# Transformer block: HGRN and mLSTM mixers, gated FFN, per-layer embedding

A Trainium2 kernel in Tile, and a series of changes to it. Each change is traced through the code, then its result is given.

The kernel runs one transformer block over 1024 tokens in four stages: `mixers`, `out_proj`, `ffn_up` and `ffn_down`. Dense projections go through `mm3`, which takes each fp32 operand already split into a high and a low part and accumulates three TensorE products in a PSUM bank. ScalarE and VectorE evacuate the banks, GpSimd takes powers and some sums and differences, and the SP and ACT queues load inputs and move intermediates between SBUF and DRAM tiles such as `g.hv_d`, `g.x1_d` and `g.pp_d`. Two of the pools that live through all stages hold tag `big`, with 4 slots for split activations, and tag `m`, with 16 slots for `mix`, `x1T` and scratch tiles. Dependencies tracked per tile and the slot counts of each tag order the work.

## The inputs

The reference program's inputs, by name, type and shape:

~~~text
x: float32 [1, 1024, 1024]
p: float32 [1, 1, 1024, 256]
w_in: float32 [1, 1024, 3592]
b_in: float32 [1, 3592]
hg_lb_logits: float32 [2, 512]
ml_conv_w: float32 [1, 4, 512]
ml_conv_b: float32 [1, 512]
hg_norm_g: float32 [1, 512]
ml_norm_g: float32 [1, 512]
w_out: float32 [1, 1024, 1024]
ln1_g: float32 [1, 1024]
ln1_b: float32 [1, 1024]
w_ffn_gate: float32 [1, 1024, 2816]
w_ffn_up: float32 [1, 1024, 2816]
w_ffn_down: float32 [1, 2816, 1024]
ln2_g: float32 [1, 1024]
ln2_b: float32 [1, 1024]
ple_w_proj: float32 [1, 256, 1024]
ple_w_gate: float32 [1, 1024, 1024]
ple_b_gate: float32 [1, 1024]
~~~

## The kernel

This version passes the check below.

~~~python
from contextlib import ExitStack
import numpy as np
import concourse.bass as bass
import concourse.tile as tile
from concourse import mybir
from concourse._compat import with_exitstack
F32 = mybir.dt.float32
F32R = mybir.dt.float32r
U8 = mybir.dt.uint8
AF = mybir.ActivationFunctionType
OP = mybir.AluOpType
AX = mybir.AxisListType
PSUM = bass.MemoryType.PSUM
DRAM = bass.MemoryType.DRAM
P = 128
S = 1024
D = 1024
NC = 8
KT = 8
DFF = 2816
NF = DFF // P
HB = 512
LEVELS = (1, 2, 4, 8, 16, 32, 64)
ALPHA = 2.0 ** 0.25
LN_EPS = 1e-5
RMS_EPS = 1e-6
NEG = -1e30
class Ctx:
    pass
@with_exitstack
def block_kernel(ctx, tc, a, out):
    g = Ctx()
    g.tc, g.nc, g.a, g.out = tc, tc.nc, a, out
    nc = tc.nc
    g.act, g.dve, g.pool, g.pe, g.sp = nc.scalar, nc.vector, nc.gpsimd, nc.tensor, nc.sync
    consts = ctx.enter_context(tc.tile_pool(name="consts", bufs=1))
    dram = ctx.enter_context(tc.tile_pool(name="dram", bufs=1, space=DRAM))
    xt = ctx.enter_context(tc.tile_pool(name="xt", bufs=4))
    mp = ctx.enter_context(tc.tile_pool(name="mp", bufs=16))
    g.hv_d = dram.tile([NC, P, 512], F32, name="hv_d")
    g.mv_d = dram.tile([NC, P, 512], F32, name="mv_d")
    g.mq_d = dram.tile([NC, P, 4, P], F32, name="mq_d")
    g.x1_d = dram.tile([NC, P, D], F32, name="x1_d")
    g.pp_d = dram.tile([NC, P, D], F32, name="pp_d")
    g.h_d = dram.tile([NF, P, S], F32, name="h_d")
    def const(name, p_=consts):
        t = p_.tile(list(a[name].shape), F32, name="c_" + name, bufs=1)
        g.sp.dma_start(t, a[name])
        return t
    def big(name):
        return xt.tile([P, KT, HB], F32R, tag="big", bufs=4, name=name)
    def mtile(name):
        return mp.tile([P, HB], F32, tag="m", bufs=16, name=name)
    def split(hi, lo, raw):
        g.act.copy(hi, raw)
        g.dve.tensor_sub(lo, raw, hi.bitcast(F32))
    def mm3(acc, lhs, rhs, first, last):
        (lh, ll), (rh, rl) = lhs, rhs
        g.pe.matmul(acc, lh, rh, start=first, stop=False)
        g.pe.matmul(acc, lh, rl, start=False, stop=False)
        g.pe.matmul(acc, ll, rh, start=False, stop=last)
    def weights(pool_, width, nraw, nhl):
        def wtile(src, n=1024):
            raw = pool_.tile([P, width], F32, name="wraw", bufs=nraw)
            g.sp.dma_start(raw[:, :n], src)
            hl = pool_.tile([P, 2, width], F32R, name="whl", bufs=nhl)
            hi, lo = hl[:, 0], hl[:, 1]
            split(hi[:, :n], lo[:, :n], raw[:, :n])
            return hi, lo
        return wtile
    def bcast(nm, p_, n=D):
        t = p_.tile([P, n], F32, name="b_" + nm, bufs=1)
        g.sp.dma_start(t, bass.AP(tensor=a[nm].tensor, offset=a[nm].offset, ap=[[0, P], [1, n]]))
        return t
    g.const, g.big, g.mtile, g.split, g.mm3, g.weights, g.bcast = const, big, mtile, split, mm3, weights, bcast
    g.ident = const("ident")
    g.ln1c = const("ln1c")
    g.m8 = consts.tile([P, 8], F32)
    g.dve.memset(g.m8, -0.5)
    def ln_rows(y, p_):
        st = p_.tile([P, 2, 6], F32, name="st6")
        for s in range(2):
            g.dve.bn_stats(st[:, s], y[:, s * HB:(s + 1) * HB])
        mv = p_.tile([P, 2], F32, name="mvs")
        g.dve.bn_aggr(mv, st)
        ve = p_.tile([P, 1], F32, name="ve")
        g.dve.tensor_scalar(ve, mv[:, 1:2], LN_EPS, None, op0=OP.add)
        rs = p_.tile([P, 1], F32, name="rsd")
        g.pool.tensor_tensor(rs, ve, g.m8[:, :1], op=OP.pow)
        g.dve.tensor_scalar(y, y, mv[:, 0:1], rs, op0=OP.subtract, op1=OP.mult)
    g.ln_rows = ln_rows
    g.mix = {}
    with tc.tile_pool(reuse_waits="tile", name="wp", bufs=3) as wp:
        g.wp = wp
        g.wtile = weights(wp, 1056, 2, 3)
        with ExitStack() as es:
            mixers(g, es)
        with ExitStack() as es:
            out_proj(g, es)
    with ExitStack() as es:
        ffn_up(g, es)
    with ExitStack() as es:
        ffn_down(g, es)
def mixers(g, es):
    a, act, dve, pool, pe, sp = g.a, g.act, g.dve, g.pool, g.pe, g.sp
    wtile, mm3, split, mtile = g.wtile, g.mm3, g.split, g.mtile
    ident = g.ident
    kc = es.enter_context(g.tc.tile_pool(reuse_waits="tile", name="kc", bufs=1))
    mx = es.enter_context(g.tc.tile_pool(reuse_waits="tile", name="mx", bufs=2))
    ps = es.enter_context(g.tc.tile_pool(reuse_waits="tile", name="psA", bufs=1, space=PSUM))
    def bank(tag, shape, name):
        return ps.tile(shape, F32, tag=tag, bufs={"ft": 2, "gt": 1, "hg": 3, "ml": 2}[tag], name=name)
    xh, xl = [], []
    for b in range(2):
        xh.append(g.big("xh"))
        xl.append(g.big("xl"))
    def load_x(k):
        for b in range(2):
            raw = mtile("xraw")
            act.dma_start(raw, a["xT"][:, k, b * HB:(b + 1) * HB])
            split(xh[b][:, k], xl[b][:, k], raw)
    mvg = [wtile(a["wt0"][:, kk], 1056) for kk in range(2)]
    gts = kc.tile([P, NC, 8], F32)
    accs = [bank(("ft", "ft", "gt", "hg", "hg", "hg", "ml", "ml")[t], [P, 512], f"tok{t}") for t in range(NC)]
    def xs(t, k):
        tt = slice((t % 4) * P, (t % 4 + 1) * P)
        return xh[t // 4][:, k, tt], xl[t // 4][:, k, tt]
    def ws(hl, k, n):
        return tuple(w[:, (k % 4) * n:(k % 4 + 1) * n] for w in hl[k // 4])
    for k in range(KT):
        load_x(k)
        for t in range(NC):
            mm3(accs[t][:, :264], xs(t, k), ws(mvg, k, 264), k == 0, k == KT - 1)
    btok = kc.tile([P, 520], F32)
    def load_btok(off, n):
        src = a["btok"]
        sp.dma_start(btok[:, :n], bass.AP(tensor=src.tensor, offset=src.offset + off, ap=[[0, P], [1, n]]))
    load_btok(0, 520)
    fbias = g.const("fbias", kc)
    lbl = g.const("lbl", kc)
    convw = g.const("convw", kc)
    convb = g.const("convb", kc)
    normg = g.const("normg", kc)
    causal = g.const("causal", kc)
    eye4 = g.const("eye4", kc)
    def stage(nm):
        return mx.tile([P, HB], F32, name="st", bufs=2)
    def put_tok(c, acc, off, n, dst):
        vs = stage("vs")
        dve.tensor_add(vs[:, :n], acc[:, :n], btok[:, off:off + n])
        if n == 264:
            dve.tensor_copy(gts[:, c], vs[:, 256:264])
        act.dma_start(dst, vs[:, 0:256])
    for t in range(NC):
        put_tok(t, accs[t], 0, 264, g.mv_d[t, :, 0:256])
    def tok_group(nm, off, dst, d0):
        hl = [wtile(a[nm][:, kk], 1024) for kk in range(2)]
        for t in range(NC):
            acc = bank("ft", [P, 512], "ft")
            for k in range(KT):
                mm3(acc[:, :256], xs(t, k), ws(hl, k, 256), k == 0, k == KT - 1)
            put_tok(t, acc, off, 256, dst[t, :, d0:d0 + 256])
    def f_tile(i, evac, tag="ft"):
        hi, lo = (t[:, :1024].rearrange("p (k f) -> p k f", k=KT) for t in wtile(a["wf"][i]))
        for b in range(2):
            acc = bank(tag, [P, 512], tag)
            for k in range(KT):
                mm3(acc, (hi[:, k], lo[:, k]), (xh[b][:, k], xl[b][:, k]), k == 0, k == KT - 1)
            evac(b, acc)
    tok_group("wt1", 264, g.mv_d, 256)
    sm = {}
    for nm in ("ab", "en", "u1", "cr", "lf", "ig"):
        sm[nm] = kc.tile([P, NC, 4], F32, name="gp_" + nm)
    z = gts[:, :, 4:8]
    ab, en, u1, cr = sm["ab"], sm["en"], sm["u1"], sm["cr"]
    dve.scalar_tensor_tensor(ab, z, -1.0, z, op0=OP.mult, op1=OP.max)
    act.activation(en, ab, AF.Exp, scale=-1.0)
    dve.tensor_scalar(u1, en, 1.0, None, op0=OP.add)
    act.activation(ab, u1, AF.Ln)
    dve.scalar_tensor_tensor(cr, u1, -1.0, en, op0=OP.add, op1=OP.subtract)
    dve.reciprocal(u1, u1)
    dve.tensor_mul(cr, cr, u1)
    dve.tensor_sub(ab, ab, cr)
    dve.scalar_tensor_tensor(sm["lf"], z, 0.0, ab, op0=OP.min, op1=OP.subtract)
    dve.tensor_copy(sm["ig"], gts[:, :, 0:4])
    nfb = kc.tile([P, 4], F32)
    dve.tensor_scalar(nfb, fbias[:, 0:4], -1.0, None, op0=OP.mult)
    lb = kc.tile([P, 4], F32)
    omlb = kc.tile([P, 4], F32)
    le = kc.tile([P, 4, 2], F32)
    lm = kc.tile([P, 4], F32)
    dve.tensor_max(lm, lbl[:, :, 0], lbl[:, :, 1])
    for r in range(2):
        dve.tensor_sub(le[:, :, r], lbl[:, :, r], lm)
    act.activation(le, le, AF.Exp)
    dve.tensor_add(lm, le[:, :, 0], le[:, :, 1])
    dve.reciprocal(lm, lm)
    dve.tensor_mul(lb, le[:, :, 0], lm)
    dve.tensor_mul(omlb, le[:, :, 1], lm)
    up = kc.tile([P, 3 + HB], F32, name="upad")
    for j in range(4):
        def conv_evac(b, acc):
            if b == 0:
                dve.memset(up[:, 0:3], 0.0)
            else:
                dve.tensor_copy(up[:, 0:3], up[:, HB:HB + 3])
            act.activation(up[:, 3:3 + HB], acc, AF.Identity, bias=fbias[:, 8 + j:9 + j], scale=1.0)
            r = stage("st")
            dve.tensor_scalar(r, up[:, 0:HB], convw[:, j, 0:1], convb[:, j:j + 1], op0=OP.mult, op1=OP.add)
            for k in range(1, 4):
                dve.scalar_tensor_tensor(r, up[:, k:k + HB], convw[:, j, k:k + 1], r,
                                         op0=OP.mult, op1=OP.add)
            act.activation(r, r, AF.Silu)
            act.dma_start(g.mq_d[4 * b:4 * b + 4, :, j].rearrange("c p t -> p c t"),
                          r.rearrange("p (c t) -> p c t", c=4))
        f_tile(8 + j, conv_evac)
    def staged(nm, n=512):
        t = g.wp.tile([P, 1056], F32, name="wraw", bufs=2)
        sp.dma_start(t[:, :n], a[nm].rearrange("p h t -> p (h t)"))
        return t[:, :n].rearrange("p (h t) -> p h t", t=P)
    sel = kc.tile([P, 2, P], F32R)
    selr = staged("sel")
    dve.tensor_copy(sel, selr[:, 0:2])
    lhsD = [kc.tile([P, P], F32R, name=f"lhsD{i}") for i in range(2)]
    wrow = [kc.tile([P, P], F32R, name=f"wrow{i}") for i in range(2)]
    for i in range(2):
        dve.tensor_copy(lhsD[i], selr[:, 2])
        dve.tensor_copy(wrow[i], selr[:, 3])
    ind = staged("ind")
    rhsD = [kc.tile([P, 4, P], F32R, name="rhsD0")] * 2
    dve.tensor_copy(rhsD[0], ind)
    rcol = [kc.tile([64, P], F32, name=f"rcol{i}") for i in range(2)]
    for i in range(2):
        dve.memset(rcol[i], 0.0)
    lvl = kc.tile([P, 7, 256], U8)
    for l0, l1 in ((0, 4), (4, 7)):
        n = (l1 - l0) * 256
        raw = g.wp.tile([P, 1056], F32, name="wraw", bufs=2)
        rv = raw[:, :n].rearrange("p (l t) -> p l t", t=256)
        sp.dma_start(rv, a["lvl"][:, l0:l1])
        dve.tensor_copy(lvl[:, l0:l1], rv)
    ones_row = kc.tile([4, P], F32)
    dve.memset(ones_row, 1.0)
    Cst = kc.tile([P, 2, 129], F32)
    dve.memset(Cst, 0.0)
    mst = [kc.tile([4, 1], F32, name=f"mst{i}") for i in range(2)]
    dve.memset(mst[0], 0.0)
    mixT = g.mix
    for k in (4, 5, 6, 7, 0, 1, 2, 3):
        for b in range(2):
            mixT[k, b] = mtile(f"mix{k}")
    def rms(tag, views, scale_r):
        sq = mx.tile([P, 4, P], F32, name="sq", bufs=1)
        for sl, v in views:
            act.activation(sq[:, sl], v, AF.Square)
        ss = mx.tile([P, 4], F32, name="ss" + tag)
        dve.tensor_reduce(ss, sq, axis=AX.X, op=OP.add)
        if scale_r is not None:
            dve.tensor_mul(ss, ss, scale_r)
            dve.tensor_mul(ss, ss, scale_r)
        dve.tensor_scalar(ss, ss, 1.0 / P, RMS_EPS, op0=OP.mult, op1=OP.add)
        rs = mx.tile([P, 4], F32, name="rs" + tag)
        pool.tensor_tensor(rs, ss, g.m8[:, :4], op=OP.pow)
        if scale_r is not None:
            dve.tensor_mul(rs, rs, scale_r)
        on = mx.tile([P, 4, P], F32, name="on" + tag, bufs=1)
        for sl, v in views:
            n = len(range(4)[sl])
            dve.tensor_mul(on[:, sl], v, rs[:, sl][:, :, None].to_broadcast([P, n, P]))
        return on
    def mlstm(c):
        i = c % 2
        qk = mx.tile([P, 4, P], F32, name="mqk")
        sp.dma_start(qk, g.mq_d[c])
        v = mx.tile([P, 4, 129], F32, name="mv")
        sp.dma_start(v[:, :, 0:P], g.mv_d[c].rearrange("p (h d) -> p h d", h=4))
        dve.memset(v[:, :, P:P + 1], 1.0)
        pg = bank("ml", [P, 2, P], "pg")
        pe.transpose(pg[0:4, 0], sm["ig"][:, c], ident)
        pe.transpose(pg[0:4, 1], sm["lf"][:, c], ident)
        mprev, mnew = mst[i], mst[1 - i]
        def row(nm, dt=F32, bufs=1):
            return mx.tile([4, P], dt, name=nm, bufs=bufs)
        gg = row("g")
        dve.tensor_tensor_scan(gg, ones_row, pg[0:4, 1], 0.0, op0=OP.mult, op1=OP.add)
        ar = row("ar")
        dve.tensor_sub(ar, pg[0:4, 0], gg)
        M = row("M")
        dve.tensor_tensor_scan(M, ar, ar, mprev, op0=OP.max, op1=OP.max)
        dve.tensor_add(mnew, gg[:, P - 1:P], M[:, P - 1:P])
        nme = mx.tile([4, 1], F32, name="nme")
        dve.tensor_scalar(nme, M[:, P - 1:P], -1.0, None, op0=OP.mult)
        mt = row("mt")
        dve.tensor_add(mt, gg, M)
        act.activation(rcol[i][32:36], mt, AF.Exp, scale=-1.0)
        act.activation(rcol[i][0:4], ar, AF.Exp, bias=nme, scale=1.0)
        wi = row("wi")
        act.activation(wi, M, AF.Exp, bias=mprev, scale=-1.0)
        mh = row("mh", F32R)
        dve.tensor_scalar(mh, M, -1.0, None, op0=OP.mult)
        ml = row("ml")
        dve.scalar_tensor_tensor(ml, M, -1.0, mh.bitcast(F32), op0=OP.mult, op1=OP.subtract)
        eb = eye4[0:4, :, None].to_broadcast([4, 4, P])
        dve.tensor_mul(rhsD[i][0:4], mh.bitcast(F32)[:, None, :].to_broadcast([4, 4, P]), eb)
        dve.tensor_mul(rhsD[i][32:36], ml[:, None, :].to_broadcast([4, 4, P]), eb)
        ah = row("ah", F32R)
        dve.tensor_copy(ah, ar)
        dve.tensor_copy(lhsD[i][64:68], ah.bitcast(F32))
        dve.tensor_sub(lhsD[i][96:100], ar, ah.bitcast(F32))
        wh = row("wh", F32R)
        dve.tensor_copy(wh, wi)
        dve.tensor_copy(wrow[i][0:4], wh.bitcast(F32))
        dve.tensor_sub(wrow[i][32:36], wi, wh.bitcast(F32))
        pc = bank("ml", [P, 64], "pc")
        pe.transpose(pc, rcol[i], ident[0:64, 0:64])
        cols = mx.tile([P, 64], F32, name="cols")
        act.copy(cols, pc)
        pw = bank("ml", [P, 2, P], "pw")
        for p in range(2):
            pe.matmul(pw[:, p], sel[:, p], wrow[i], start=True, stop=True)
        qw = mx.tile([P, 2, P], F32, name="qw", bufs=1)
        dve.scalar_tensor_tensor(qw, qk[:, 0:2], 0.125, pw, op0=OP.mult, op1=OP.mult)
        wold = mx.tile([P, 2], F32, name="wold")
        dve.tensor_copy(wold, pw[:, :, P - 1])
        pd = bank("ml", [P, 4, P], "pd")
        pe.matmul(pd, lhsD[i], rhsD[i], start=True, stop=True)
        E = mx.tile([P, 4, P], F32, name="E")
        dve.tensor_tensor(E, pd, causal[:, None, :].to_broadcast([P, 4, P]), op=OP.min)
        act.activation(E, E, AF.Exp)
        for q in range(2):
            pr = slice(64 * q, 64 * q + 64)
            pq = bank("ml", [P, 2, P], "pq")
            for p in range(2):
                pe.matmul(pq[:, p], qk[pr, 2 + p], qk[pr, p], start=True, stop=True)
            Eq = E[:, q::2]
            dve.scalar_tensor_tensor(Eq, pq, 0.125, Eq, op0=OP.mult, op1=OP.mult)
        pk = bank("ml", [P, 2, P], "pk")
        for p in range(2):
            pe.transpose(pk[:, p], qk[:, 2 + p], ident)
        kws = mx.tile([P, 4, 64], F32, name="kws", bufs=1)
        dve.tensor_mul(kws, pk.rearrange("p a (b d) -> p (a b) d", b=2),
                       cols[:, 0:4, None].to_broadcast([P, 4, 64]))
        views = []
        den = mx.tile([P, 4], F32, name="den")
        for q in range(2):
            pr = slice(64 * q, 64 * q + 64)
            pn = bank("ml", [P, 2, 129], "pn")
            for p in range(2):
                pe.matmul(pn[:, p], E[:, 2 * p + q], v[:, 2 * p + q], start=True, stop=c == 0)
                if c:
                    pe.matmul(pn[:, p], qw[pr, p], Cst[pr, p], start=False, stop=True)
            dn = den[:, q::2]
            dve.tensor_max(dn, pn[:, :, P], cols[:, 32 + q:36:2])
            dve.scalar_tensor_tensor(dn, pn[:, :, P], -1.0, dn, op0=OP.mult, op1=OP.max)
            views.append((slice(q, 4, 2), pn[:, :, 0:P]))
        dve.reciprocal(den, den)
        if c < NC - 1:
            pst = bank("ml", [P, 2, 129], "pst")
            for h in range(4):
                pe.matmul(pst[64 * (h % 2):64 * (h % 2) + 64, h // 2], kws[:, h], v[:, h], start=True, stop=True)
            for p in range(2):
                dve.scalar_tensor_tensor(Cst[:, p], Cst[:, p], wold[:, p:p + 1], pst[:, p], op0=OP.mult, op1=OP.add)
        on = rms("m", views, den)
        pt = bank("ml", [P, 4, P], "pt")
        for h in range(4):
            pe.transpose(pt[:, h], on[:, h], ident)
        tt = slice((c % 4) * P, (c % 4 + 1) * P)
        for h in range(4):
            act.copy(mixT[4 + h, c // 4][:, tt], pt[:, h])
    for c in range(NC):
        mlstm(c)
    def hf_tile(h):
        r = []
        def evac(b, acc):
            f = mx.tile([P, HB], F32, name="f")
            k = mx.tile([P, HB], F32, name="k", bufs=3)
            act.activation(f, acc, AF.Sigmoid, bias=fbias[:, h:h + 1], scale=1.0)
            act.activation(k, acc, AF.Sigmoid, bias=nfb[:, h:h + 1], scale=-1.0)
            dve.tensor_scalar(f, f, omlb[:, h:h + 1], lb[:, h:h + 1], op0=OP.mult, op1=OP.add)
            dve.tensor_scalar(k, k, omlb[:, h:h + 1], None, op0=OP.mult)
            r.append((f, k))
        f_tile(h, evac)
        return r
    def hq_tile(h):
        r = []
        def evac(b, acc):
            q = mx.tile([P, HB], F32, name="q", bufs=3)
            act.activation(q, acc, AF.Silu, bias=fbias[:, 4 + h:5 + h], scale=1.0)
            r.append(q)
        f_tile(4 + h, evac)
        return r
    state = {}
    def hgrn(h, b, q, k, f):
        v = mx.tile([P, 4, P], F32, name="hv")
        sp.dma_start(v, g.hv_d[4 * b:4 * b + 4, :, h * P:(h + 1) * P].rearrange("c p d -> p c d"))
        q, k, f = (t.rearrange("p (c t) -> p c t", c=4) for t in (q, k, f))
        A = mx.tile([P, 4, P], F32, name="A")
        pd = bank("hg", [P, 4, P], "sc")
        for c in range(4):
            pe.matmul(pd[:, c], k[:, c], q[:, c], start=True, stop=True)
        dve.tensor_mul(A, pd, ident[:, None, :].to_broadcast([P, 4, P]))
        dve.tensor_mul(q, q, f)
        tot = f.rearrange("p c t -> p (c t)")
        for li, L in enumerate(LEVELS):
            pd = bank("hg", [P, 4, P], "sc")
            n = 2 * L
            if L == 64:
                for c in range(4):
                    pe.matmul(pd[0:64, c, 0:64], k[:, c, 0:64], q[:, c, 64:128], start=True, stop=True)
                act.copy(A[0:64, :, 64:128], pd[0:64, :, 0:64])
            else:
                for c in range(4):
                    pe.matmul(pd[:, c], k[:, c], q[:, c], start=True, stop=True)
                vw = lambda t: t.rearrange("p h (b n) -> p (h b) n", n=n)[:, :, L:n]
                dve.copy_predicated(vw(A), lvl[:, li].rearrange("p (b l) -> p b l", l=L), vw(pd))
            nb = 256 // L
            tv = tot.rearrange("p (b two) -> p b two", two=2)
            qv = q.rearrange("p h (b n) -> p (h b) n", n=n)[:, :, L:n]
            kv = k.rearrange("p h (b n) -> p (h b) n", n=n)[:, :, 0:L]
            dve.tensor_mul(qv, qv, tv[:, :, 0:1].to_broadcast([P, nb, L]))
            dve.tensor_mul(kv, kv, tv[:, :, 1:2].to_broadcast([P, nb, L]))
            nt = mx.tile([P, nb], F32, name=f"tot{L}", bufs=1 if L < 64 else 2)
            dve.tensor_mul(nt, tv[:, :, 0], tv[:, :, 1])
            tot = nt
        pk = bank("hg", [P, 4, P], "pkt")
        for c in range(4):
            pe.transpose(pk[:, c], k[:, c], ident)
        kt = mx.tile([P, 4, P], F32, name="kt", bufs=1)
        act.copy(kt, pk)
        pst = bank("hg", [P, 4, P], "hst")
        for c in range(4):
            pe.matmul(pst[:, c], kt[:, c], v[:, c], start=True, stop=True)
        Sn = mx.tile([P, 4, P], F32, name="Sn", bufs=2)
        for c in range(4):
            prev = Sn[:, c - 1] if c else state.get(h)
            if prev is None:
                dve.tensor_copy(Sn[:, c], pst[:, c])
            else:
                dve.scalar_tensor_tensor(Sn[:, c], prev, tot[:, c:c + 1], pst[:, c], op0=OP.mult, op1=OP.add)
        po = bank("hg", [P, 4, P], "po")
        for c in range(4):
            prev = Sn[:, c - 1] if c else state.get(h)
            pe.matmul(po[:, c], A[:, c], v[:, c], start=True, stop=prev is None)
            if prev is not None:
                pe.matmul(po[:, c], q[:, c], prev, start=False, stop=True)
        state[h] = Sn[:, 3]
        on = rms("h", [(slice(0, 4), po)], None)
        pt = bank("hg", [P, 4, P], "pt")
        for c in range(4):
            pe.transpose(pt[:, c], on[:, c], ident)
        act.copy(mixT[h, b], pt.rearrange("p c t -> p (c t)"))
    def head(h):
        fk = hf_tile(h)
        qs = hq_tile(h)
        for b in range(2):
            hgrn(h, b, qs[b], fk[b][1], fk[b][0])
    load_btok(520, 512)
    for hp in range(2):
        tok_group(f"wt{2 + hp}", 256 * hp, g.hv_d, 256 * hp)
        head(2 * hp)
        head(2 * hp + 1)
    for s in range(2):
        pw = wtile(a["wpp"][s])
        for b in range(2):
            ph, pl = (t[:, :1024].rearrange("p (k t) -> p k t", k=2) for t in wtile(a["pT"][b]))
            for t in range(4):
                tt = slice(t * P, (t + 1) * P)
                pp = bank("gt", [P, 512], "pp")
                for k in range(2):
                    ks = slice(k * HB, (k + 1) * HB)
                    mm3(pp, (ph[:, k, tt], pl[:, k, tt]), tuple(w[:, ks] for w in pw), k == 0, k == 1)
                r = stage("ppo")
                act.copy(r, pp)
                act.dma_start(g.pp_d[4 * b + t, :, s * HB:(s + 1) * HB], r)
    for j in (4, 5, 6, 7, 0, 1, 2, 3):
        def gate_evac(b, acc):
            r = stage("st")
            act.activation(r, acc, AF.Silu if j < 4 else AF.Sigmoid, bias=fbias[:, 12 + j:13 + j], scale=1.0)
            m = mixT[j, b]
            dve.scalar_tensor_tensor(m, m, normg[:, j:j + 1], r, op0=OP.mult, op1=OP.mult)
        f_tile(12 + j, gate_evac, "gt")
KORD = (4, 5, 6, 7, 0, 1, 2, 3)
def out_proj(g, es):
    a, act, dve, pool, pe, sp = g.a, g.act, g.dve, g.pool, g.pe, g.sp
    wtile, mm3, split = g.wtile, g.mm3, g.split
    lnp = es.enter_context(g.tc.tile_pool(reuse_waits="tile", name="lnp", bufs=2))
    ps = es.enter_context(g.tc.tile_pool(reuse_waits="tile", name="psB", bufs=1, space=PSUM))
    g.x1T = {}
    def acc_bank(name):
        return ps.tile([P, 512], F32, tag="wo", bufs=6, name=name)
    mixhl = []
    for b in range(2):
        mixhl.append((g.big("mixh"), g.big("mixl")))
        for k in KORD:
            split(mixhl[b][0][:, k], mixhl[b][1][:, k], g.mix[k, b])
    def w_out(b):
        mh, ml = mixhl[b]
        ys = [lnp.tile([P, D], F32, name="y", bufs=4) for _ in range(4)]
        for t in range(4):
            act.dma_start(ys[t], a["x"][(4 * b + t) * P:(4 * b + t + 1) * P])
        for s in range(2):
            accs = [acc_bank(f"wo{t}") for t in range(4)]
            for i, k in enumerate(KORD):
                if i % 2 == 0:
                    hi, lo = wtile(a["wo"][s, k // 2])
                ks = slice((k % 2) * HB, (k % 2 + 1) * HB)
                for t in range(4):
                    tt = slice(t * P, (t + 1) * P)
                    mm3(accs[t], (mh[:, k, tt], ml[:, k, tt]), (hi[:, ks], lo[:, ks]), i == 0, i == KT - 1)
            for t in range(4):
                hs = slice(s * HB, (s + 1) * HB)
                dve.scalar_tensor_tensor(ys[t][:, hs], ys[t][:, hs], ALPHA, accs[t], op0=OP.mult, op1=OP.add)
        for t in range(4):
            g.ln_rows(ys[t], lnp)
        for k in range(KT):
            pt = ps.tile([P, 4, P], F32, tag="pt", bufs=2, name="pt")
            for t in range(4):
                pe.transpose(pt[:, t], ys[t][:, k * P:(k + 1) * P], g.ident)
            g.x1T[k, b] = g.mtile(f"x1T{k}")
            act.activation(g.x1T[k, b], pt.rearrange("p c t -> p (c t)"), AF.Identity,
                           bias=g.ln1c[:, 1, k:k + 1], scale=g.ln1c[:, 0, k:k + 1])
        for t in range(4):
            act.dma_start(g.x1_d[4 * b + t], ys[t])
    w_out(0)
    g.XA = x_combo(g, g.big("XA"), [(0, 0)], dve, g.mtile)
    g.XB = x_combo(g, g.big("XB"), [(0, 0), ((4, 0), OP.add)], dve, g.mtile)
    w_out(1)
def x_combo(g, t, terms, eng, tmp):
    for k in range(4):
        k0, b0 = terms[0]
        raw = g.x1T[k0 + k, b0]
        if len(terms) > 1:
            (k1, b1), op = terms[1]
            raw = tmp("xs")
            eng.tensor_tensor(raw, g.x1T[k0 + k, b0], g.x1T[k1 + k, b1], op=op)
        g.split(t[:, k], t[:, 4 + k], raw)
    return t
def ffn_up(g, es):
    a, act, dve, pool, pe, sp = g.a, g.act, g.dve, g.pool, g.pe, g.sp
    cb = es.enter_context(g.tc.tile_pool(reuse_waits="tile", name="cb", bufs=3))
    fs = es.enter_context(g.tc.tile_pool(reuse_waits="tile", name="fs", bufs=3))
    fw = es.enter_context(g.tc.tile_pool(reuse_waits="tile", name="fw", bufs=4))
    ps = es.enter_context(g.tc.tile_pool(reuse_waits="tile", name="psC", bufs=2, space=PSUM))
    def summed(name):
        return fw.tile([P, HB], F32, tag="ws", bufs=3, name=name)
    combo = lambda t, terms, eng: x_combo(g, t, terms, eng, summed)
    def cbt(name):
        return cb.tile([P, KT, HB], F32R, tag="cb", bufs=3, name=name)
    ADD, SUB = OP.add, OP.subtract
    XA, XB = g.XA, g.XB
    XD = combo(g.big("XD"), [(0, 1), ((4, 1), ADD)], dve)
    XC = combo(g.big("XC"), [(4, 1)], dve)
    XE = combo(cbt("XE"), [(0, 0), ((4, 1), ADD)], pool)
    XF = combo(cbt("XF"), [(0, 1), ((0, 0), SUB)], dve)
    XG = combo(cbt("XG"), [(4, 0), ((4, 1), SUB)], pool)
    def product(name, wa, wb, op, xc):
        raw = wa
        if wb is not None:
            raw = summed("wsum")
            dve.tensor_tensor(raw, wa, wb, op=op)
        hi = fw.tile([P, 4, P], F32R, name="fhi", bufs=8)
        lo = fw.tile([P, 4, P], F32R, name="flo", bufs=8)
        g.split(hi.rearrange("p k f -> p (k f)"), lo.rearrange("p k f -> p (k f)"), raw)
        acc = ps.tile([P, HB], F32, tag="q", bufs=8, name=name)
        for k in range(4):
            g.mm3(acc, (hi[:, k], lo[:, k]), (xc[:, k], xc[:, 4 + k]), k == 0, k == 3)
        return acc
    def keep(acc, name):
        t = fs.tile([P, HB], F32, tag="S", bufs=3, name=name)
        act.copy(t, acc)
        return t
    for f in range(NF):
        G = fw.tile([P, 1024], F32, name="wG", bufs=2)
        sp.dma_start(G, a["wg"][f])
        U = fw.tile([P, 1024], F32, name="wU", bufs=2)
        sp.dma_start(U, a["wu"][f])
        g0, g1, u0, u1 = G[:, 0:HB], G[:, HB:], U[:, 0:HB], U[:, HB:]
        s3 = keep(product("m3", u0, u1, SUB, XA), "s3")
        m5 = product("m5", u1, None, None, XB)
        c12 = g.mtile("c12")
        dve.tensor_add(c12, m5, s3)
        s2 = keep(product("m2", g0, None, None, XD), "s2")
        d = g.mtile("d")
        pool.tensor_sub(d, s3, s2)
        m4 = product("m4", g1, g0, SUB, XC)
        c21 = g.mtile("c21")
        dve.tensor_add(c21, m4, s2)
        sil1 = g.mtile("sil1")
        act.activation(sil1, c21, AF.Silu)
        s1 = keep(product("m1", g0, u1, ADD, XE), "s1")
        pool.tensor_add(d, d, s1)
        w = g.mtile("w")
        pool.tensor_sub(w, c21, c12)
        dve.tensor_add(w, w, d)
        m6 = product("m6", g0, u0, ADD, XF)
        h1 = g.mtile("h1")
        dve.tensor_add(h1, m6, d)
        dve.tensor_mul(h1, h1, sil1)
        act.dma_start(g.h_d[f, :, HB:], h1)
        m7 = product("m7", g1, u1, ADD, XG)
        sil0 = g.mtile("sil0")
        dve.tensor_add(sil0, m7, w)
        act.activation(sil0, sil0, AF.Silu)
        dve.tensor_mul(sil0, sil0, c12)
        act.dma_start(g.h_d[f, :, 0:HB], sil0)
def ffn_down(g, es):
    a, act, dve, pool, pe, sp = g.a, g.act, g.dve, g.pool, g.pe, g.sp
    mm3, split = g.mm3, g.split
    wd = es.enter_context(g.tc.tile_pool(reuse_waits="tile", name="wd", bufs=3))
    fp = es.enter_context(g.tc.tile_pool(reuse_waits="tile", name="fp", bufs=2))
    ps = es.enter_context(g.tc.tile_pool(reuse_waits="tile", name="psD", bufs=1, space=PSUM))
    wtile = g.weights(wd, 1024, 3, 3)
    ln2g, ln2b, pleb = (g.bcast(n, fp) for n in ("ln2g", "ln2b", "pleb"))
    ln1g, ln1b = (g.bcast(n, fp) for n in ("ln1g", "ln1b"))
    for r in (ln1g, ln1b):
        dve.tensor_scalar(r, r, ALPHA, None, op0=OP.mult)
    def acc_bank(name):
        return ps.tile([P, 512], F32, tag="dn", bufs=6, name=name)
    def down(b):
        ys = [fp.tile([P, D], F32, name="y", bufs=8) for _ in range(4)]
        for t in range(4):
            act.dma_start(ys[t], g.x1_d[4 * b + t])
            dve.tensor_mul(ys[t], ys[t], ln1g)
            dve.tensor_add(ys[t], ys[t], ln1b)
        for s in range(2):
            accs = [acc_bank(f"dn{t}") for t in range(4)]
            for f in range(NF):
                if f % 2 == 0:
                    hi, lo = wtile(a["wd"][s, f // 2])
                ks = slice((f % 2) * HB, (f % 2 + 1) * HB)
                hr = g.mtile("hr")
                sp.dma_start(hr, g.h_d[f, :, b * HB:(b + 1) * HB])
                hh = fp.tile([P, HB], F32R, name="hh", bufs=3)
                hl = fp.tile([P, HB], F32R, name="hl", bufs=3)
                split(hh, hl, hr)
                for t in range(4):
                    tt = slice(t * P, (t + 1) * P)
                    mm3(accs[t], (hh[:, tt], hl[:, tt]), (hi[:, ks], lo[:, ks]), f == 0, f == NF - 1)
            for t in range(4):
                ss = slice(s * HB, (s + 1) * HB)
                dve.tensor_add(ys[t][:, ss], ys[t][:, ss], accs[t])
        x2h, x2l = g.big("x2h"), g.big("x2l")
        for t in range(4):
            tt = slice(t * P, (t + 1) * P)
            g.ln_rows(ys[t], fp)
            dve.tensor_mul(ys[t], ys[t], ln2g)
            dve.tensor_add(ys[t], ys[t], ln2b)
            for j in range(2):
                pt = ps.tile([P, 4, P], F32, tag="pt", bufs=2, name="pt")
                for q in range(4):
                    pe.transpose(pt[:, q], ys[t][:, (4 * j + q) * P:(4 * j + q + 1) * P], g.ident)
                js = slice(4 * j, 4 * j + 4)
                split(x2h[:, js, tt], x2l[:, js, tt], pt)
        return ys, x2h, x2l
    def ple(b, ys, x2h, x2l):
        for s in range(2):
            ss = slice(s * HB, (s + 1) * HB)
            w4 = None
            accs = [acc_bank(f"pg{t}") for t in range(4)]
            for k in range(KT):
                if k % 2 == 0:
                    hi, lo = wtile(a["wpg"][s, k // 2])
                ks = slice((k % 2) * HB, (k % 2 + 1) * HB)
                for t in range(4):
                    tt = slice(t * P, (t + 1) * P)
                    mm3(accs[t], (x2h[:, k, tt], x2l[:, k, tt]), (hi[:, ks], lo[:, ks]), k == 0, k == KT - 1)
            for t in range(4):
                pp = g.mtile("pp")
                sp.dma_start(pp, g.pp_d[4 * b + t, :, ss])
                zg = fp.tile([P, HB], F32, name="zg")
                dve.tensor_add(zg, accs[t], pleb[:, ss])
                act.activation(zg, zg, AF.Sigmoid)
                dve.tensor_mul(zg, zg, pp)
                o = fp.tile([P, HB], F32, name="o")
                dve.tensor_add(o, zg, ys[t][:, ss])
                act.dma_start(g.out[(4 * b + t) * P:(4 * b + t + 1) * P, ss], o)
    parts = [down(b) for b in range(2)]
    for b in range(2):
        ple(b, *parts[b])
def _layout(inputs):
    i = {k: np.asarray(v) for k, v in inputs.items()}
    c = np.ascontiguousarray
    w = i["w_in"][0]
    bi = i["b_in"][0]
    HQ, HF, HV, HG, MQ, MK, MV, MO, GT = 0, 512, 1024, 1536, 2048, 2304, 2560, 3072, 3584
    cols = [HF + 128 * h for h in range(4)] + [HQ + 128 * h for h in range(4)]
    cols += [MQ, MQ + 128, MK, MK + 128]
    cols += [HG + 128 * h for h in range(4)] + [MO + 128 * h for h in range(4)]
    def ftile(m, c0):
        return m[:, c0:c0 + P].reshape(-1, P, P).transpose(1, 0, 2).reshape(P, -1)
    def tokw(m):
        n = m.shape[1]
        return c(m.reshape(2, 4, P, n).transpose(2, 0, 1, 3).reshape(P, 2, 4 * n))
    def halves(m):
        kk = m.shape[0] // 256
        return c(m.reshape(kk, 2, P, 2, HB).transpose(3, 0, 2, 1, 4).reshape(2, kk, P, 2 * HB))
    toks = [np.concatenate([w[:, MV:MV + 256], w[:, GT:GT + 8]], 1)]
    toks += [w[:, o:o + 256] for o in (MV + 256, HV, HV + 256)]
    r = {}
    r["x"] = i["x"][0]
    r["xT"] = c(i["x"][0].T.reshape(KT, P, S).transpose(1, 0, 2))
    r["pT"] = c(i["p"][0, 0].T.reshape(2, P, 2, HB).transpose(2, 1, 0, 3).reshape(2, P, 2 * HB))
    r["wf"] = c(np.stack([ftile(w, k) for k in cols]))
    for n, t in enumerate(toks):
        r[f"wt{n}"] = tokw(t)
    r["btok"] = c(np.concatenate([bi[MV:MV + 256], bi[GT:GT + 8], bi[MV + 256:MV + 512], bi[HV:HV + 512]]))
    r["fbias"] = c(np.stack([bi[k:k + P] for k in cols], 1))
    r["lbl"] = c(i["hg_lb_logits"].reshape(2, 4, P).transpose(2, 1, 0))
    r["convw"] = c(i["ml_conv_w"][0].reshape(4, 4, P).transpose(2, 1, 0))
    r["convb"] = c(i["ml_conv_b"][0].reshape(4, P).T)
    r["normg"] = c(np.concatenate([i["hg_norm_g"][0].reshape(4, P), i["ml_norm_g"][0].reshape(4, P)]).T)
    r["ln1c"] = c(np.stack([i["ln1_g"][0].reshape(KT, P).T, i["ln1_b"][0].reshape(KT, P).T], 1))
    r["wo"] = halves(i["w_out"][0])
    r["wg"] = c(np.stack([ftile(i["w_ffn_gate"][0], f * P) for f in range(NF)]))
    r["wu"] = c(np.stack([ftile(i["w_ffn_up"][0], f * P) for f in range(NF)]))
    r["wd"] = halves(i["w_ffn_down"][0])
    r["wpp"] = halves(i["ple_w_proj"][0])[:, 0]
    r["wpg"] = halves(i["ple_w_gate"][0])
    for nm, k in (("ln1g", "ln1_g"), ("ln1b", "ln1_b"), ("ln2g", "ln2_g"), ("ln2b", "ln2_b"), ("pleb", "ple_b_gate")):
        r[nm] = c(i[k][0])
    return r
def _shape_constants():
    r = {}
    r["ident"] = np.eye(P, dtype=np.float32)
    s = np.arange(P)
    lvl = np.zeros((P, 7, 4, 64), np.float32)
    for li, L in enumerate(LEVELS):
        tsec = s[(s // L) % 2 == 1]
        m = (s[:, None] // (2 * L) == tsec[None] // (2 * L)) & ((s[:, None] // L) % 2 == 0)
        lvl[:, li] = m[:, None, :]
    r["lvl"] = lvl.reshape(P, 7, 256)
    r["causal"] = np.where(s[:, None] <= s[None], 0.0, NEG).astype(np.float32)
    eye4 = np.zeros((P, 4), np.float32)
    eye4[:4] = np.eye(4)
    r["eye4"] = eye4
    sel = np.zeros((P, 4, P), np.float32)
    for p in range(2):
        for q in range(2):
            for base in (0, 32):
                sel[base + 2 * p + q, p, 64 * q:64 * q + 64] = 1.0
    sel[0:4, 2] = 1.0
    sel[32:36, 2] = 1.0
    r["sel"] = sel
    ind = np.zeros((P, 4, P), np.float32)
    for h in range(4):
        ind[64 + h, h] = 1.0
        ind[96 + h, h] = 1.0
    r["ind"] = ind
    return r
def kernel(**inputs):
    import concourse.bacc as bacc
    from concourse.bass_utils import run_bass_kernel_spmd as run
    nc = bacc.Bacc("TRN2", target_bir_lowering=False, num_devices=1)
    arrays = {**_layout(inputs), **_shape_constants()}
    args = {}
    feed = {}
    for name, v in arrays.items():
        v = np.ascontiguousarray(v)
        feed["in_" + name] = v
        args[name] = nc.dram_tensor("in_" + name, v.shape, mybir.dt.from_np(v.dtype), kind="ExternalInput").ap()
    out = nc.dram_tensor("out_0", (S, D), F32, kind="ExternalOutput").ap()
    with tile.TileContext(nc) as tc:
        block_kernel(tc, args, out)
    r = run(nc, [feed], core_ids=[0])
    return r.results[0]["out_0"].reshape(1, S, D)
~~~

## The check

Each version is built for the chip and then run in the instruction-level simulator with its race detector on. The run must end, and the outputs must be finite and agree with the reference within bounds. A version can fail by a data race (a PSUM bank conflict among them), a semaphore race, a deadlock, NaN or inf, wrong values, a read of memory that it has not written, or a refusal by the build. The simulator fills memory that was never written with NaN and refuses most reads of bytes that still belong to an earlier tile. Tile gives a tile its slot at its first write; tiles of one tag take their slots in the order in which the code first writes them, while other ready work may be reordered; a deadlock over slots is found when the kernel is built.

## Change 1, to the kernel above

~~~diff
--- before.py
+++ after.py
@@ -197,18 +197,17 @@
     dve.reciprocal(lm, lm)
     dve.tensor_mul(lb, le[:, :, 0], lm)
     dve.tensor_mul(omlb, le[:, :, 1], lm)
-    up = kc.tile([P, 3 + HB], F32, name="upad")
     for j in range(4):
+        up = mx.tile([P, 3 + S], F32, name="upad", bufs=1)
+        dve.memset(up[:, 0:3], 0.0)
         def conv_evac(b, acc):
-            if b == 0:
-                dve.memset(up[:, 0:3], 0.0)
-            else:
-                dve.tensor_copy(up[:, 0:3], up[:, HB:HB + 3])
-            act.activation(up[:, 3:3 + HB], acc, AF.Identity, bias=fbias[:, 8 + j:9 + j], scale=1.0)
+            act.activation(up[:, 3 + b * HB:3 + (b + 1) * HB], acc, AF.Identity,
+                           bias=fbias[:, 8 + j:9 + j], scale=1.0)
             r = stage("st")
-            dve.tensor_scalar(r, up[:, 0:HB], convw[:, j, 0:1], convb[:, j:j + 1], op0=OP.mult, op1=OP.add)
+            s0 = b * HB
+            dve.tensor_scalar(r, up[:, s0:s0 + HB], convw[:, j, 0:1], convb[:, j:j + 1], op0=OP.mult, op1=OP.add)
             for k in range(1, 4):
-                dve.scalar_tensor_tensor(r, up[:, k:k + HB], convw[:, j, k:k + 1], r,
+                dve.scalar_tensor_tensor(r, up[:, s0 + k:s0 + k + HB], convw[:, j, k:k + 1], r,
                                          op0=OP.mult, op1=OP.add)
             act.activation(r, r, AF.Silu)
             act.dma_start(g.mq_d[4 * b:4 * b + 4, :, j].rearrange("c p t -> p c t"),
@@ -373,7 +372,7 @@
         r = []
         def evac(b, acc):
             f = mx.tile([P, HB], F32, name="f")
-            k = mx.tile([P, HB], F32, name="k", bufs=3)
+            k = mx.tile([P, HB], F32, name="k")
             act.activation(f, acc, AF.Sigmoid, bias=fbias[:, h:h + 1], scale=1.0)
             act.activation(k, acc, AF.Sigmoid, bias=nfb[:, h:h + 1], scale=-1.0)
             dve.tensor_scalar(f, f, omlb[:, h:h + 1], lb[:, h:h + 1], op0=OP.mult, op1=OP.add)
~~~

The change gives each conv group j a fresh full-length `up` tile from `mx` with one slot, replacing the shared half-length buffer with carried columns, and cuts `k` in `hf_tile` to the pool's two slots. Two things are to be checked: whether every shifted window of `up` read for b = 1 covers only columns already written for that j, and whether two `k` slots suffice until `hgrn` has read both halves.

The memset writes columns 0 to 2 of `up`. The activation writes `up[:, 3 + b * HB:3 + (b + 1) * HB]`: columns 3 to 514 for b = 0 and 515 to 1026 for b = 1. For b = 1, `s0` is 512, so the four windows start at 512 to 515 and end at 1023 to 1026. Columns 512 to 514 come from the b = 0 activation on the same tile, so every window is written and carries the three preceding tokens. With one slot, the memset for the next j waits for the last window read of this j, which needs nothing later. The bytes balance: 4108 added, 2060 dropped from `kc`, 2048 dropped with the third `k` slot.

`hf_tile(h)` writes one `k` per half, so two are live. The next `k` is first written in `hf_tile(h + 1)` and waits for `pe.transpose(pk[:, c], k[:, c], ident)` in `hgrn(h, 0)`. That call needs `q` from `hq_tile(h)`, rows of `g.hv_d` and `hg` banks, all from earlier code. `ft` banks also go out in code order, so `hq_tile(h)` has its banks first, and two slots suffice.

Verdict: it passes the check.

Result: the version passed the check.

## Change 2, to the kernel above

~~~diff
--- before.py
+++ after.py
@@ -478,13 +478,14 @@
             act.activation(r, acc, AF.Silu if j < 4 else AF.Sigmoid, bias=fbias[:, 12 + j:13 + j], scale=1.0)
             m = mixT[j, b]
             dve.scalar_tensor_tensor(m, m, normg[:, j:j + 1], r, op0=OP.mult, op1=OP.mult)
-        f_tile(12 + j, gate_evac, "gt")
+        f_tile(12 + j, gate_evac)
 KORD = (4, 5, 6, 7, 0, 1, 2, 3)
 def out_proj(g, es):
     a, act, dve, pool, pe, sp = g.a, g.act, g.dve, g.pool, g.pe, g.sp
     wtile, mm3, split = g.wtile, g.mm3, g.split
-    lnp = es.enter_context(g.tc.tile_pool(reuse_waits="tile", name="lnp", bufs=2))
-    ps = es.enter_context(g.tc.tile_pool(reuse_waits="tile", name="psB", bufs=1, space=PSUM))
+    lnp = es.enter_context(g.tc.tile_pool(name="lnp", bufs=2))
+    ps = es.enter_context(g.tc.tile_pool(name="psB", bufs=1, space=PSUM))
+    ln1g, ln1b = g.bcast("ln1g", lnp), g.bcast("ln1b", lnp)
     g.x1T = {}
     def acc_bank(name):
         return ps.tile([P, 512], F32, tag="wo", bufs=6, name=name)
~~~

The change moves the gate tiles to the `ft` PSUM tag, drops `reuse_waits="tile"` from `lnp` and `psB`, and loads `ln1g` and `ln1b` into `lnp`. Two things are to be checked: whether first writes into `lnp` and `psB` still wait for the last accesses to the `mixers` tiles beneath them, and whether `lnp` with two more D-wide tiles fits in SBUF beside `wp`, `xt` and `mp`.

The first writes into `lnp` are the two `bcast` loads, and those into `psB` fill `wo` accumulators. A tile's release depends on all of its accessors, and the plain `tile_pool` call still has its waits generated from those accesses. `psB` takes 6 + 2 banks over the 2 + 1 + 3 + 2 of `psA`. Every access to `mixers` tiles stands earlier in the code and none waits for a tile of `out_proj`, so the waits hold and close no circle. The gate tiles, now on `ft`, follow all other `ft` tiles in code order, and the activation into `r` frees each bank.

Per partition, `consts` takes 608 bytes, `xt` 4 × 16384, `mp` 16 × 2048 and `wp` 33792: 132704 in all. `lnp` adds 4 × 4096 for `y`, 2 × 4096 for the new tiles and under 512 for `ln_rows`, which stays below 158000. The Trainium skill, "SBUF — State Buffer", gives about 208 KiB usable, so it fits. The two loaded tiles have no reader and alter no value.

Verdict: it passes the check.

Result: the version passed the check.

## Change 3, to the kernel above

~~~diff
--- before.py
+++ after.py
@@ -531,7 +531,7 @@
         raw = g.x1T[k0 + k, b0]
         if len(terms) > 1:
             (k1, b1), op = terms[1]
-            raw = tmp("xs")
+            raw = g.mtile("xs")
             eng.tensor_tensor(raw, g.x1T[k0 + k, b0], g.x1T[k1 + k, b1], op=op)
         g.split(t[:, k], t[:, 4 + k], raw)
     return t
~~~

The change makes `x_combo` take its `xs` temporary from `g.mtile` for every caller, leaving the `tmp` argument unused. Two things are to be checked: whether the four `xs` tiles of `XB` find tag `m` slots between the `x1T` tiles of the two `w_out` calls, and whether a tag `m` slot is free for each `xs` in `ffn_up` while `x1T` tiles still have later readers.

`mixhl` splits all 16 `mix` tiles before `w_out(0)`, so their tag `m` slots come free. `w_out(0)` then puts 8 `x1T` tiles in tag `m`, and `XB` adds 4 `xs` tiles: 12 of 16 slots. Each `xs` is released by its split, and the 8 `x1T` tiles of `w_out(1)` bring the count to 16. The first place holds.

`ffn_up` begins with `XD`, whose first `xs` is the next tag `m` tile, and 16 of 16 slots hold `x1T`. For b = 0, tiles 0 to 3 are still to be read by `XE` and `XF`, and tiles 4 to 7 by `XG`. For b = 1, tiles 0 to 3 are still to be read by `XD` and `XF`, and tiles 4 to 7 by `XD`, `XC`, `XE` and `XG`. So each `x1T` has its last read in `XF` or `XG`.

Both of those read `x1T` in a `tensor_tensor` that writes an `xs`, and tiles of one tag are first written in code order. The `xs` of `XF` and `XG` stand behind that of `XD`, which waits for a slot only they can free. The circle is closed.

Verdict: it deadlocks.

Result: the version deadlocked.

~~~text
DeadlockException: Deadlock detected!
Tile wG_5879 (needed by I-5880, InstDMACopy from kernel.py::574) is waiting for a slot of tag 'wG' (without tag= or offset=, a tile's tag is its name) of pool 'fw' (bufs=2); all of that tag's slots are held by wG_5559, wG_5719.
Tile wU_5881 (needed by I-5882, InstDMACopy from kernel.py::576) is waiting for a slot of tag 'wU' (without tag= or offset=, a tile's tag is its name) of pool 'fw' (bufs=2); all of that tag's slots are held by wU_5561, wU_5721.
Tile wsum_5695 (needed by I-5696, InstTensorTensor from kernel.py::560) is waiting for a slot of tag 'ws' of pool 'fw' (bufs=3); all of that tag's slots are held by wsum_5624, wsum_5647, wsum_5672.
[cut]
~~~

## Change 4, to the kernel above

~~~diff
--- before.py
+++ after.py
@@ -488,13 +488,10 @@
     g.x1T = {}
     def acc_bank(name):
         return ps.tile([P, 512], F32, tag="wo", bufs=6, name=name)
-    mixhl = []
-    for b in range(2):
-        mixhl.append((g.big("mixh"), g.big("mixl")))
+    def w_out(b):
+        mh, ml = g.big("mixh"), g.big("mixl")
         for k in KORD:
-            split(mixhl[b][0][:, k], mixhl[b][1][:, k], g.mix[k, b])
-    def w_out(b):
-        mh, ml = mixhl[b]
+            split(mh[:, k], ml[:, k], g.mix[k, b])
         ys = [lnp.tile([P, D], F32, name="y", bufs=4) for _ in range(4)]
         for t in range(4):
             act.dma_start(ys[t], a["x"][(4 * b + t) * P:(4 * b + t + 1) * P])
@@ -522,16 +519,16 @@
         for t in range(4):
             act.dma_start(g.x1_d[4 * b + t], ys[t])
     w_out(0)
-    g.XA = x_combo(g, g.big("XA"), [(0, 0)], dve, g.mtile)
-    g.XB = x_combo(g, g.big("XB"), [(0, 0), ((4, 0), OP.add)], dve, g.mtile)
+    g.XA = x_combo(g, g.big("XA"), [(0, 0)], dve)
+    g.XB = x_combo(g, g.big("XB"), [(0, 0), ((4, 0), OP.add)], dve)
     w_out(1)
-def x_combo(g, t, terms, eng, tmp):
+def x_combo(g, t, terms, eng):
     for k in range(4):
         k0, b0 = terms[0]
         raw = g.x1T[k0 + k, b0]
         if len(terms) > 1:
             (k1, b1), op = terms[1]
-            raw = tmp("xs")
+            raw = g.mtile("xs")
             eng.tensor_tensor(raw, g.x1T[k0 + k, b0], g.x1T[k1 + k, b1], op=op)
         g.split(t[:, k], t[:, 4 + k], raw)
     return t
@@ -543,7 +540,7 @@
     ps = es.enter_context(g.tc.tile_pool(reuse_waits="tile", name="psC", bufs=2, space=PSUM))
     def summed(name):
         return fw.tile([P, HB], F32, tag="ws", bufs=3, name=name)
-    combo = lambda t, terms, eng: x_combo(g, t, terms, eng, summed)
+    combo = lambda t, terms, eng: x_combo(g, t, terms, eng)
     def cbt(name):
         return cb.tile([P, KT, HB], F32R, tag="cb", bufs=3, name=name)
     ADD, SUB = OP.add, OP.subtract
~~~

The change splits the `mix` tiles inside each `w_out(b)` rather than all beforehand, and takes every `xs` in `x_combo` from `g.mtile`. Two things are to be checked: whether `XB`'s `xs` tiles can get tag `m` slots before `w_out(1)` has split its `mix` tiles, and whether `XD`'s `xs` tiles in `ffn_up` can get them while `x1T` tiles still have later readers.

All 16 tag `m` slots hold `mix` after `mixers`. The split in `w_out(0)` reads the 8 tiles of b = 0, and the 8 `x1T` tiles of b = 0 take their slots. The 8 `mix` tiles of b = 1 remain, so 16 of 16 are held when `XB` asks for its first `xs`.

A `mix` tile of b = 1 is released only by the split in `w_out(1)`, which writes `mh` and `ml`. Those are tag `big`, and their first writes come after that of `XB` in code order. `XB` is first written by `g.split(t[:, k], t[:, 4 + k], raw)`, whose `raw` is the waiting `xs`. The `x1T` tiles free nothing: `XF` and `XG` read them later, and also need `x1T` of b = 1 from `w_out(1)`. So `xs` waits for `mix`, `mix` for `mh`, `mh` for `XB`, and `XB` for `xs`.

`XD` holds a second fault: its `xs` would face 16 `x1T` tiles whose last readers, `XF` and `XG`, write later `xs` tiles. `XB` comes first in tag `m` order, so its circle is met first.

Verdict: it deadlocks.

Result: the version deadlocked.

~~~text
DeadlockException: Deadlock detected!
Tile fhi_5584 (needed by I-5586, InstTensorCopy from kernel.py::55) is waiting for a slot of tag 'fhi' (without tag= or offset=, a tile's tag is its name) of pool 'fw' (bufs=8); all of that tag's slots are held by fhi_5405, fhi_5424, fhi_5443, fhi_5466, fhi_5489, fhi_5514, fhi_5537, fhi_5565.
Tile wG_5879 (needed by I-5880, InstDMACopy from kernel.py::571) is waiting for a slot of tag 'wG' (without tag= or offset=, a tile's tag is its name) of pool 'fw' (bufs=2); all of that tag's slots are held by wG_5559, wG_5719.
Tile wU_5881 (needed by I-5882, InstDMACopy from kernel.py::573) is waiting for a slot of tag 'wU' (without tag= or offset=, a tile's tag is its name) of pool 'fw' (bufs=2); all of that tag's slots are held by wU_5561, wU_5721.
[cut]
~~~

## Change 5, to the kernel above

~~~diff
--- before.py
+++ after.py
@@ -606,22 +606,17 @@
 def ffn_down(g, es):
     a, act, dve, pool, pe, sp = g.a, g.act, g.dve, g.pool, g.pe, g.sp
     mm3, split = g.mm3, g.split
-    wd = es.enter_context(g.tc.tile_pool(reuse_waits="tile", name="wd", bufs=3))
-    fp = es.enter_context(g.tc.tile_pool(reuse_waits="tile", name="fp", bufs=2))
-    ps = es.enter_context(g.tc.tile_pool(reuse_waits="tile", name="psD", bufs=1, space=PSUM))
+    wd = es.enter_context(g.tc.tile_pool(name="wd", bufs=3))
+    fp = es.enter_context(g.tc.tile_pool(name="fp", bufs=2))
+    ps = es.enter_context(g.tc.tile_pool(name="psD", bufs=1, space=PSUM))
     wtile = g.weights(wd, 1024, 3, 3)
     ln2g, ln2b, pleb = (g.bcast(n, fp) for n in ("ln2g", "ln2b", "pleb"))
-    ln1g, ln1b = (g.bcast(n, fp) for n in ("ln1g", "ln1b"))
-    for r in (ln1g, ln1b):
-        dve.tensor_scalar(r, r, ALPHA, None, op0=OP.mult)
     def acc_bank(name):
         return ps.tile([P, 512], F32, tag="dn", bufs=6, name=name)
     def down(b):
         ys = [fp.tile([P, D], F32, name="y", bufs=8) for _ in range(4)]
         for t in range(4):
             act.dma_start(ys[t], g.x1_d[4 * b + t])
-            dve.tensor_mul(ys[t], ys[t], ln1g)
-            dve.tensor_add(ys[t], ys[t], ln1b)
         for s in range(2):
             accs = [acc_bank(f"dn{t}") for t in range(4)]
             for f in range(NF):
@@ -638,7 +633,7 @@
                     mm3(accs[t], (hh[:, tt], hl[:, tt]), (hi[:, ks], lo[:, ks]), f == 0, f == NF - 1)
             for t in range(4):
                 ss = slice(s * HB, (s + 1) * HB)
-                dve.tensor_add(ys[t][:, ss], ys[t][:, ss], accs[t])
+                dve.scalar_tensor_tensor(ys[t][:, ss], ys[t][:, ss], ALPHA, accs[t], op0=OP.mult, op1=OP.add)
         x2h, x2l = g.big("x2h"), g.big("x2l")
         for t in range(4):
             tt = slice(t * P, (t + 1) * P)
~~~

The change removes the `ln1g` and `ln1b` steps from `ffn_down`, applies `ALPHA` when adding `accs`, and drops `reuse_waits="tile"` from its three pools. Two things are to be checked: whether the rows read from `g.x1_d` already carry the first layer norm's gain and bias, and whether first writes into `wd`, `fp` and `psD` wait for the last accesses to the `ffn_up` tiles beneath them.

`ln_rows` ends with `g.dve.tensor_scalar(y, y, mv[:, 0:1], rs, op0=OP.subtract, op1=OP.mult)`, which leaves the bare normalised row n in `ys[t]`. The gain and bias in `g.ln1c` enter only in the activation that writes `g.x1T[k, b]` from `pt`; nothing writes them back to `ys`. `act.dma_start(g.x1_d[4 * b + t], ys[t])` therefore stores n. The removed lines formed ALPHA · (n · gain + bias), since both vectors had been multiplied by `ALPHA`. The new line adds ALPHA · n to `accs[t]`.

The residual thus lacks ALPHA · (n · (gain − 1) + bias), which differs by column, while the FFN term still comes from `x1T` with gain and bias. The second layer norm takes one mean and one deviation per row and cannot undo a column factor. `ln1_g` and `ln1_b` are input vectors, not constants one and zero.

At the second place, `psD` takes 6 + 2 banks over the 8 `q` banks of `psC`. Tile releases depend on all accessors, so the plain pools still wait for `ffn_up`. The output is finite and ordered, but carries wrong values.

Verdict: it gives wrong values.

Result: the version gave wrong values.

~~~text
output 0 (1, 1024, 1024): relative error 4.506e-01 (under 2e-2 is asked for); farthest at (0, 781, 59): -4.2306437492370605 for 5.716866970062256
~~~

## Change 6, to the kernel above

~~~diff
--- before.py
+++ after.py
@@ -479,6 +479,19 @@
             m = mixT[j, b]
             dve.scalar_tensor_tensor(m, m, normg[:, j:j + 1], r, op0=OP.mult, op1=OP.mult)
         f_tile(12 + j, gate_evac, "gt")
+    wpp = [wtile(a["wpp"][s]) for s in range(2)]
+    for b in range(2):
+        ph, pl = (t[:, :1024].rearrange("p (k t) -> p k t", k=2) for t in wtile(a["pT"][b]))
+        for t in range(4):
+            tt = slice(t * P, (t + 1) * P)
+            for s in range(2):
+                pp = bank("gt", [P, 512], "pp")
+                for k in range(2):
+                    ks = slice(k * HB, (k + 1) * HB)
+                    mm3(pp, (ph[:, k, tt], pl[:, k, tt]), tuple(w[:, ks] for w in wpp[s]), k == 0, k == 1)
+                r = stage("ppo")
+                act.copy(r, pp)
+                act.dma_start(g.pp_d[4 * b + t, :, s * HB:(s + 1) * HB], r)
 KORD = (4, 5, 6, 7, 0, 1, 2, 3)
 def out_proj(g, es):
     a, act, dve, pool, pe, sp = g.a, g.act, g.dve, g.pool, g.pe, g.sp
~~~

The change appends to `mixers` a second computation of the `wpp` projection into `g.pp_d`, with both `wpp` weight tiles held across the loop over b. Two things are to be checked: whether `whl`'s three slots let the `pT` tile for b = 1 be written while both `wpp` tiles are still to be read, and whether the repeated writes to `g.pp_d` are ordered after the first and carry equal values.

`wpp` is built by two `wtile` calls and fills 2 of the 3 `whl` slots until the last b = 1 products, those of t = 3. The `pT` tile for b = 0 takes the third. Its readers are 8 accumulations, four t by two s, each of 6 matmuls into the single `gt` bank, and `act.copy(r, pp)` empties that bank each time into one of 2 `st` slots. None of these needs the `pT` tile for b = 1, so its slot comes free and b = 1 takes it. Each `wraw` is released by its own split, and the `wo` weights come later in code order.

`g.pp_d` is a tile of the `dram` pool, so the second write of `g.pp_d[4 * b + t, :, s * HB:(s + 1) * HB]` is ordered after the first by the tracked write-after-write dependence. The read in `ple` depends on both. For each b, t and s, the operands `a["pT"][b]` and `a["wpp"][s]`, the splits and the order of k are those of the earlier loop. The nesting of s differs and `pT` is loaded once per b, which changes no operand, so equal values land.

Verdict: it passes the check.

Result: the version passed the check.

## Change 7, to the kernel above

~~~diff
--- before.py
+++ after.py
@@ -63,8 +63,8 @@
         def wtile(src, n=1024):
             raw = pool_.tile([P, width], F32, name="wraw", bufs=nraw)
             g.sp.dma_start(raw[:, :n], src)
-            hl = pool_.tile([P, 2, width], F32R, name="whl", bufs=nhl)
-            hi, lo = hl[:, 0], hl[:, 1]
+            hi = pool_.tile([P, width], F32R, name="whi", bufs=nhl)
+            lo = pool_.tile([P, width], F32R, name="wlo", bufs=nhl)
             split(hi[:, :n], lo[:, :n], raw[:, :n])
             return hi, lo
         return wtile
@@ -90,7 +90,7 @@
         g.dve.tensor_scalar(y, y, mv[:, 0:1], rs, op0=OP.subtract, op1=OP.mult)
     g.ln_rows = ln_rows
     g.mix = {}
-    with tc.tile_pool(reuse_waits="tile", name="wp", bufs=3) as wp:
+    with tc.tile_pool(name="wp", bufs=3) as wp:
         g.wp = wp
         g.wtile = weights(wp, 1056, 2, 3)
         with ExitStack() as es:
~~~

The change splits the `whl` tile of `weights` into separate `whi` and `wlo` tiles with `nhl` slots each, and drops `reuse_waits="tile"` from `wp`. Two things are to be checked: whether each `whi` and `wlo` pair keeps its slots until the last `mm3` that reads it without blocking later tiles, and whether memory shared between `wp` and other pools is reused only after its last access.

`split` first writes `whi` by `act.copy` and `wlo` by `tensor_sub`, over the same `[:, :n]` columns that the products read. Each `mm3` reads both parts, so both tiles of a pair stay held through the last `mm3` on them. The most pairs needed at once is two, in `mvg`, in `hl` of `tok_group` and in `pw` with a `pT` tile, against `nhl` = 3. A later `whi` or `wlo` waits for the split and the matmuls of an older pair, and those need no later pair: every tag hands out its slots in code order. Each `wraw` that `wtile` fills is released once both parts are written. In `wp` the bytes of the pairs stay at 3 × 2 × 4224 = 25344, and in `wd` at 3 × 2 × 4096.

`wp` opens while `consts`, `xt` and `mp` are open and stay open, and no SBUF pool has closed before it. Its memory has no earlier tile to wait for, so dropping the argument removes no wait on entry. After it closes, `cb`, `fs` and `fw` keep their own argument, and the release of each `whi`, `wlo` and `wraw` depends on all accessors. Reuse follows the last access.

Verdict: it passes the check.

Result: the version passed the check.
